# A change to a kernel

A Trainium2 kernel in raw Bass. Each change is traced through the code before it is run; then its result is given, and at the end why.

## The inputs

From the reference program:

~~~python
D_MODEL = 1024
BATCH = 1
SEQ = 1024
DEPTH = 2
HEAD_DIM = 64
N_RET_HEADS = 6
N_GM_HEADS = 4
N_FOX_HEADS = 6
D_RET = N_RET_HEADS * HEAD_DIM
D_GM = N_GM_HEADS * HEAD_DIM
D_FOX = N_FOX_HEADS * HEAD_DIM
D_MIX = D_RET + D_GM + D_FOX
CHUNK = 128
D_FF = 2816
CONV_W = 3
ROPE_BASE = 10000.0
EPS = 1e-6
NEG_INF = -1e30
SPLIT_SIZES = (D_RET, D_RET, D_RET, D_RET, D_GM, D_GM, D_FOX, D_FOX, D_FOX, N_FOX_HEADS)
D_IN = sum(SPLIT_SIZES)
kernel_name = "hybrid_retention_gmlp_fox_block"
_drawn_inputs = setup_inputs
def setup_inputs(seed: int = 0) -> dict:
    key = jax.random.key(seed)
    ks = jax.random.split(key, 20)
    L, D = DEPTH, D_MODEL
    def nrm(k, shape, s):
        return jax.random.normal(k, shape, jnp.float32) * s
    return {
        "x": nrm(ks[0], (BATCH, SEQ, D), 1.0),
        "c": nrm(ks[1], (BATCH, D), 1.0),
        "ada_w": nrm(ks[2], (L, D, 6 * D), 0.5 * D ** -0.5),
        "ada_b": nrm(ks[3], (L, 6 * D), 0.02),
        "norm1_g": 1.0 + nrm(ks[4], (L, D), 0.02),
        "w_in": nrm(ks[5], (L, D, D_IN), D ** -0.5),
        "ret_norm_g": 1.0 + nrm(ks[6], (L, N_RET_HEADS, HEAD_DIM), 0.02),
        "gm_ln_g": 1.0 + nrm(ks[7], (L, D_GM), 0.02),
        "gm_ln_b": nrm(ks[8], (L, D_GM), 0.02),
        "gm_ws": nrm(ks[9], (L, N_GM_HEADS, CHUNK, CHUNK), CHUNK ** -0.5),
        "gm_bs": 1.0 + nrm(ks[10], (L, N_GM_HEADS, CHUNK), 0.02),
        "fox_qn_g": 1.0 + nrm(ks[11], (L, HEAD_DIM), 0.02),
        "fox_kn_g": 1.0 + nrm(ks[12], (L, HEAD_DIM), 0.02),
        "fox_bf": jax.random.uniform(ks[13], (L, N_FOX_HEADS), jnp.float32, 2.0, 6.0),
        "w_o": nrm(ks[14], (L, D_MIX, D), D_MIX ** -0.5),
        "norm2_g": 1.0 + nrm(ks[15], (L, D), 0.02),
        "w_up": nrm(ks[16], (L, D, 2 * D_FF), D ** -0.5),
        "conv_w": nrm(ks[17], (L, CONV_W, 2 * D_FF), CONV_W ** -0.5),
        "conv_b": nrm(ks[18], (L, 2 * D_FF), 0.02),
        "w_down": nrm(ks[19], (L, D_FF, D), D_FF ** -0.5),
    }
def setup_inputs(seed=0):
    import zlib
    import numpy as np
    out = dict(_drawn_inputs(seed))
    spreads = {}
    factors = {'norm1_g': 6.683,
     'ret_norm_g': 8.0,
     'gm_ln_g': 8.0,
     'gm_ln_b': 8.0,
     'gm_bs': 8.0,
     'fox_qn_g': 8.0,
     'fox_kn_g': 8.0,
     'norm2_g': 6.637,
     'conv_b': 7.145}
    for name, (base, spread) in spreads.items():
        noise = np.random.default_rng([zlib.crc32(name.encode()), seed]).standard_normal(out[name].shape)
        drawn = base * np.exp(spread * noise) if base else spread * noise
        out[name] = __import__('jax').numpy.asarray(drawn.astype(out[name].dtype))
    for name, factor in factors.items():
        out[name] = (out[name] * factor).astype(out[name].dtype)
    return out
~~~

## The kernel

This version passes the check below. Parts that the changes do not touch are left out, as marked.

~~~python
from contextlib import ExitStack
import concourse.bass as bass
from concourse import mybir
import numpy as np
F32 = mybir.dt.float32
F32R = mybir.dt.float32r
BF16 = mybir.dt.bfloat16
ALU = mybir.AluOpType
ACT = mybir.ActivationFunctionType
AX = mybir.AxisListType
P = 128
D = 1024
S = 1024
L = 2
KT = D // P
TT = S // P
# ... lines 17 to 20 left out
DG = GH * DH
FF = 2816
FT = FF // P
GROUPS = (6, 5)
EPS = 1e-6
MROW, CROW = 96, 64
C3 = 3 * P
CV = DG + 6
# ... lines 29 to 31 left out
class Tally:
    ORDER = (("norm1", 1), ("gm", 1), ("pair", PAIRS - 1), ("last", 1), ("wo", 1), ("norm2", 1))
    ROUND = (("upF", 1), ("upA", GROUPS[0] - 1), ("dnA", KT // 2), ("upB", GROUPS[1]), ("dnB", KT // 2))
    def __init__(self, sem, unit=1, before=0, rounds=2, **per_trip):
        per_trip.setdefault("last", per_trip.get("pair", 0))
        per_trip.setdefault("upF", per_trip.get("upA", 0))
        self.rounds = rounds
        self.sem, self.n, self.unit, self.before = sem, per_trip, unit, before
        self.start, at = {}, 0
        for phase, trips in self.ORDER:
            self.start[phase] = at
            at += trips * per_trip.get(phase, 0)
        self.head, at = at, 0
        for phase, trips in self.ROUND:
            self.start[phase] = at
            at += trips * per_trip.get(phase, 0)
        self.round = at
        self.layer = self.head + rounds * self.round
    def at(self, pos, k=0):
        l, phase = pos[0], pos[1]
        base = self.start[phase] + k + self.before
        v = l * (self.layer * self.unit)
        if phase in ("upF", "upA", "dnA", "upB", "dnB"):
            base += self.head
            if self.rounds == 2:
                base += pos[2] * self.round
            trip = pos[3]
        else:
            trip = pos[2] if len(pos) > 2 else 0
        if self.n.get(phase, 0):
            v = v + trip * (self.n[phase] * self.unit)
        return v + (base * self.unit + (self.unit == 1))
def units():
    return [(h, g, j, max(0, j - 4 * g) * P) for h in range(2) for g in range(2) for j in range(4 * g + 4)]
def build(nc, t):
    ctx = ExitStack()
    with ctx:
        base = (nc.sbuf_base + 63) // 64 * 64
        top = [base]
        def at(name, shape, dt, offset):
            return nc.alloc_sbuf_tensor_at(name, shape, dt, offset=offset)
        def put(name, shape, dt=F32):
            size = int(np.prod(shape[1:])) * (2 if dt == BF16 else 4)
# ... lines 75 to 80 stand in the diff
        mixr = at("mixr", [P, KT, S], F32, hlo_at)
        WCOL = KT * C3
        whi_at, wlo_at = [], []
        whi, wlo, wraw = [], [], []
        for b in range(2):
            whi_at.append(top[0])
# ... lines 87 to 111 left out
        dots = put("dots", [P, 48])
        dot = put("dot", [P, 2])
        adab = put("adab", [P, L, 48])
        n1g = put("n1g", [P, L, KT])
        n2g = put("n2g", [P, L, KT])
        mcol = put("mcol", [P, 48])
# ... lines 118 to 136 left out
        e_at = top[0]
# ... lines 138 to 146 left out
        vg = at("vg", [P, TT, DG], F32, e_at)
        ug = at("ug", [P, TT, DG], F32, e_at + 8192)
# ... lines 149 to 165 left out
        rkT = at("rkT", [P, S], F32, e_at + 28672)
        sil = at("sil", [P, S], F32, e_at + 32768)
        qd = [at(f"qd{i}", [P, P], F32, e_at + 18432 + 512 * i) for i in range(2)]
        end = e_at + 36864
        fmix = at("fmix", [P, S], F32, end)
        sc = [at(f"sc{i}", [P, 2 * P], F32, o) for i, o in enumerate((e_at + 19456, end + 4096))]
# ... lines 172 to 181 stand in the diff
        mixd = nc.dram_tensor("mixd", [KT, P, S], F32, kind="Internal").ap()
        cumd = nc.dram_tensor("cumd", [6, S], F32, kind="Internal").ap()
        def sem(name):
            return ctx.enter_context(nc.semaphore(name))
        updn = dict(upF=0, upA=1, upB=1)
        dn = dict(upF=1, dnA=1, dnB=1)
        full = [Tally(sem(f"full{b}"), **n) for b, n in enumerate([
            dict(gm=5, pair=8, wo=4, **updn),
            dict(gm=5, pair=8),
            dict(gm=3, pair=22, wo=4, **updn),
            dict(gm=2, pair=11),
            dict(gm=3, pair=21, **dn),
# ... lines 194 to 196 left out
        free = [Tally(sem(f"free{b}"), **n) for b, n in enumerate([
# ... lines 198 to 202 left out
            dict(gm=2, pair=9),
# ... lines 204 to 213 stand in the diff
        sq_done = Tally(sem("sq_done"), before=8, rounds=1, wo=8, dnB=2)
        acc_step = Tally(sem("acc_step"), before=8, rounds=1, wo=8, dnB=2)
        rstd_done = Tally(sem("rstd_done"), norm1=1, norm2=1)
        h_full = Tally(sem("h_full"), norm1=8, norm2=8)
        h_hi = Tally(sem("h_hi"), norm1=8, norm2=8, wo=8)
# ... lines 219 to 228 stand in the diff
        fg_scaled = Tally(sem("fg_scaled"), gm=1)
        prep = Tally(sem("prep"), norm1=9)
        v_gelu = Tally(sem("v_gelu"), gm=8)
        ln_step = Tally(sem("ln_step"), gm=26)
        ln_rs = Tally(sem("ln_rs"), gm=2)
# ... lines 234 to 236 left out
        gate_s = Tally(sem("gate_s"), gm=3)
        cum_out = Tally(sem("cum_out"), 16, gm=1)
        fq_in = Tally(sem("fq_in"), pair=8)
        rq_in = Tally(sem("rq_in"), pair=8)
        f_sq = Tally(sem("f_sq"), pair=1)
        f_ss = Tally(sem("f_ss"), pair=1)
        f_rs = Tally(sem("f_rs"), pair=2)
# ... lines 244 to 270 left out
        def start_at_one(eng, *tallies):
            for tally in tallies:
                eng.sem_inc(tally.sem, 1)
        def own(eng):
            eng.sem_inc(passed[eng.engine], 1)
        def banks(lead):
            return ps[:, lead:lead + 2, :].rearrange("p b c -> p (b c)")
        def chunk(buf, cols, k):
            return buf[:, 0:k * cols].rearrange("p (k c) -> p k c", k=k)
        def mlp_phases(eng, l, j, up, down, between=None):
            for n, (phase_up, phase_dn) in enumerate((("upA", "dnA"), ("upB", "dnB"))):
# ... lines 282 to 287 left out
                if between is not None and n == 1 and j == 1:
                    between(l)
                with eng.Fori(0, KT // 2 - 1) as o:
# ... lines 291 to 301 stand in the diff
                sp.dma_start(dst.ap(), t[name]).then_inc(const_in, 16)
# ... lines 303 to 319 stand in the diff
                def pair(pos, p):
# ... lines 321 to 324 left out
                    sp.dma_start(chunk(wraw[0], C3, KT), t["w_mix"][l, 2 * p]).then_inc(w_raw[0].sem, 16)
                    sp.wait_ge(full[6].sem, full[6].at(pos))
                    own(sp)
                    sp.dma_start(chunk(wgraw, P, KT), t["w_gate"][l, p]).then_inc(wg_raw.sem, 16)
# ... lines 329 to 348 left out
                for k in MIX_EARLY:
# ... lines 350 to 375 stand in the diff
                            own(sp)
                            sp.wait_ge(full[4 + 2 * b].sem, full[4 + 2 * b].at(pos))
                            own(sp)
# ... lines 379 to 386 stand in the diff
            start_at_one(pool, prep, ws_mask)
            pool.memset(maskb.ap(), 0.0).then_inc(mask_zero, 1)
            pool.memset(maskT.ap(), 0.0).then_inc(mask_zero, 1)
            pool.dma_start(condb.ap(), t["c"].partition_broadcast(P)).then_inc(c_in.sem, 16)
# ... lines 391 to 396 left out
            with pool.Fori(0, L) as l:
                n1 = (l, "norm1")
# ... lines 399 to 446 left out
                    pool.wait_ge(cum_out.sem, cum_out.at((l, "pair", 0)))
# ... lines 448 to 470 left out
                pool.dma_start(condo.ap(), t["c"].partition_broadcast(P)).then_inc(c_in.sem, 16)
                pool.wait_ge(pv_done.sem, pv_done.at(wo))
# ... lines 473 to 479 stand in the diff
            pool.wait_ge(free[4].sem, free[4].at(end))
# ... lines 481 to 485 left out
        def _(pe):
# ... lines 487 to 490 left out
            def tokens(b, cols, pos, n0):
                hi, lo = chunk(whi[b], cols, KT), chunk(wlo[b], cols, KT)
# ... lines 493 to 511 left out
            def norm(pos, acc, sq):
                pe.wait_ge(free[6].sem, free[6].at(pos))
                pe.wait_ge(free[7].sem, free[7].at(pos))
                pe.wait_ge(acc_step.sem, acc_step.at(pos))
                for s in range(2):
                    pe.matmul(ps[:, 6 + s, :], ones.ap(), acc[:, s * HALF:(s + 1) * HALF], start=True, stop=False)
                pe.wait_ge(sq_done.sem, sq_done.at(pos))
                for s in range(2):
                    mm = pe.matmul(ps[:, 6 + s, :], ones.ap(), sq[1][:, s * HALF:(s + 1) * HALF], start=False, stop=True)
                mm.then_inc(full[6].sem, 1)
            start_at_one(pe, *full, pv_done, y_done, sc_second)
            pe.wait_ge(const_in, 16 * NCONST)
            pe.wait_ge(mask_set, 2)
# ... lines 525 to 535 stand in the diff
                        mm = three(ps[:, i, 0:CV], hhi[:, k, i * P:(i + 1) * P], hlo[:, k, i * P:(i + 1) * P],
                                   hi[:, k, :], lo[:, k, :], k == 0, k == KT - 1)
# ... lines 538 to 572 left out
                    pe.wait_ge(prep.sem, prep.at((l, "norm1"), 9))
# ... lines 574 to 680 left out
                for o in range(KT):
                    lead = 2 * (o % 2)
                    b, c, first, cols = ((0, o, 0, C3), (1, o - 3, 0, C3), (0, o - 6, 4, 2 * P))[o // 3]
                    pe.wait_ge(free[lead].sem, free[lead].at(wo, o // 2))
                    if o % 3 == 0:
                        pe.wait_ge(w_lo[b].sem, w_lo[b].at(wo, first + 4))
                    def ready(k):
                        pe.wait_ge(h_lo.sem, h_lo.at(wo, MIX_ORDER.index(k) + 1))
                    features(lead, chunk(whi[b], cols, KT)[:, :, c * P:(c + 1) * P],
                             chunk(wlo[b], cols, KT)[:, :, c * P:(c + 1) * P], hhi, hlo, MIX_ORDER, ready if o == 0 else None)
                norm((l, "norm2"), acc2, sq2)
# ... lines 692 to 698 stand in the diff
                            if lead == 0:
                                features(*w[b])
                        if lead:
                            for k in range(KT):
                                pe.wait_ge(h_lo.sem, h_lo.at((l, "norm2"), k + 1))
                                for b in range(2):
                                    features(*w[b], part=(k,), done=(k == KT - 1))
                    def down(pos, n, o, following):
                        for b in range(2):
                            pe.wait_ge(w_lo[b].sem, w_lo[b].at(pos, 1))
                            pe.wait_ge(free[4 + 2 * b].sem, free[4 + 2 * b].at(pos))
                            def ready(k):
                                pe.wait_ge(g_lo.sem, g_lo.at((l, ("upF", "upB")[n], j, 0), k + 1))
# ... lines 712 to 715 left out
        def _(act):
            def split_hi(b, pos, pieces, size, k=0, raw=0):
                act.wait_ge(w_raw[b].sem, w_raw[b].at(pos, raw + 1))
# ... lines 719 to 724 stand in the diff
                act.activation(rstd.ap(), banks(6), ACT.Ln, scale=1.0 / D, bias=epsc.ap()).then_inc(free[6].sem, 1)
                act.wait_ge(free[6].sem, free[6].at(pos, 1))
                act.activation(rstd.ap(), rstd.ap(), ACT.Exp, scale=-0.5).then_inc(rstd_done.sem, 1)
                for k in range(KT):
# ... lines 729 to 747 stand in the diff
                    act.wait_ge(full[i].sem, full[i].at(gm, 1))
                    act.activation(vg[:, i, :], ps[:, i, 0:DG], ACT.Gelu_apprx_tanh).then_inc(v_gelu.sem, 1)
                for i in range(TT):
                    act.wait_ge(full[i % 2].sem, full[i % 2].at(gm, i // 2 + 2))
                    act.activation(ug[:, i, :], ps[:, i % 2, 0:DG], ACT.Gelu_apprx_tanh).then_inc(free[i % 2].sem, 1)
                    if i == 3:
                        act.wait_ge(ln_step.sem, ln_step.at(gm, 16))
                        act.activation(lnrs.ap(), lnmv[:, :, 1], ACT.Ln, bias=epsc.ap()).then_inc(ln_rs.sem, 1)
# ... lines 756 to 771 left out
                    act.wait_ge(prep.sem, prep.at((l, "norm1"), 9))
# ... lines 773 to 789 left out
                    act.wait_ge(fg_scaled.sem, fg_scaled.at((l, "gm"), 1))
# ... lines 791 to 832 left out
                act.copy(hhi[:, MIX_ORDER[7], :], ry.ap()).then_inc(h_hi.sem, 1)
                act.wait_ge(c_in.sem, c_in.at(wo, 1))
                act.activation(condo.ap(), condo.ap(), ACT.Silu).then_inc(cond_done.sem, 1)
                for o in range(KT):
                    act.wait_ge(free[2 * (o % 2)].sem, free[2 * (o % 2)].at(wo, o // 2 + 1))
                    if o >= 2:
                        act.wait_ge(acc_step.sem, acc_step.at(wo, o))
# ... lines 840 to 846 stand in the diff
                for j in range(2):
# ... lines 848 to 857 stand in the diff
                                act.wait_ge(g_lo.sem, g_lo.at(pos))
                            act.activation(y.ap(), banks(lead + 2 * b), ACT.Identity, bias=cb[:, bass.ds(f, 1), b],
# ... lines 860 to 872 stand in the diff
                                split_block(b, following)
                        for b in range(2 * n * j):
                            act.wait_ge(free[4 + 2 * b].sem, free[4 + 2 * b].at(pos, 1))
                            act.wait_ge(acc_step.sem, acc_step.at(pos, b))
                            act.activation(sq1[b].ap(), x[:, bass.ds(2 * o + b, 1), :].rearrange("p a s -> p (a s)"),
                                           ACT.Square).then_inc(sq_done.sem, 1)
                    mlp_phases(act, l, j, up, down)
        @block.vector
        def _(dve):
            def split_lo(b, pos, pieces, size, k=0):
                n = size // pieces
                for i in range(pieces):
                    dve.wait_ge(w_hi[b].sem, w_hi[b].at(pos, k + i + 1))
# ... lines 886 to 891 stand in the diff
                for k in range(KT + 1):
                    if k < KT:
                        if k >= 2:
                            dve.wait_ge(h_lo.sem, h_lo.at(pos, k - 1))
                        dve.scalar_tensor_tensor(hf[k % 2].ap(), x[:, k, :], mcol[:, scale + k:scale + k + 1], rstd.ap(),
                                                 ALU.mult, ALU.mult).then_inc(h_full.sem, 1)
                    if k > 0:
                        m = k - 1
                        dve.wait_ge(h_hi.sem, h_hi.at(pos, m + 1))
                        dve.scalar_tensor_tensor(hlo[:, m, :], hf[m % 2].ap(), mcol[:, shift + m:shift + m + 1],
                                                 hhi[:, m, :].bitcast(F32), ALU.add, ALU.subtract).then_inc(h_lo.sem, 1)
            def add_squares(acc, slot, step_pos, k, sq_pos, n):
                dve.wait_ge(sq_done.sem, sq_done.at(sq_pos, n))
                dve.wait_ge(acc_step.sem, acc_step.at(step_pos, k - 1))
# ... lines 906 to 923 stand in the diff
                dve.wait_ge(sq_done.sem, k + 2)
                dve.wait_ge(acc_step.sem, k + 2)
                dve.tensor_tensor(acc1.ap(), acc1.ap(), sq1[k % 2].ap(), ALU.add).then_inc(acc_step.sem, 1)
            with dve.Fori(0, L) as l:
                n1 = (l, "norm1")
# ... lines 929 to 942 stand in the diff
                    dve.wait_ge(v_gelu.sem, v_gelu.at(gm, i + 1))
                    dve.tensor_copy(fl[:, i, :], ps[:, i, DG:CV]).then_inc(free[i].sem, 1)
                    dve.bn_stats(lnst[:, i, :], vg[:, i, :]).then_inc(ln_step.sem, 1)
# ... lines 946 to 949 left out
                dve.wait_ge(ln_rs.sem, ln_rs.at(gm, 2))
# ... lines 951 to 980 left out
                def pair(pos, p, following, last):
                    dve.wait_ge(wg_hi.sem, wg_hi.at(pos, 1))
                    dve.tensor_tensor(wglo.ap(), wgraw.ap(), wghi[:, :].bitcast(F32), ALU.subtract).then_inc(wg_lo.sem, 1)
                    dve.wait_ge(prep.sem, prep.at((l, "norm1"), 9))
# ... lines 985 to 1038 left out
                    for n, (h, g) in enumerate(((0, 0), (0, 1), (1, 0), (1, 1))):
# ... lines 1040 to 1042 left out
                        if n:
                            before = (free[6].sem, free[6].at(pos, 2)), (free[7].sem, free[7].at(pos, 1)), \
# ... lines 1045 to 1081 left out
                    if last:
                        for n, k in enumerate(MIX_ORDER[:7]):
                            dve.wait_ge(h_hi.sem, h_hi.at(following, n + 1))
                            raw = fmix.ap() if n == 6 else mixr[:, k, :]
# ... lines 1086 to 1096 left out
                pair((l, "last"), PAIRS - 1, wo, True)
                dve.wait_ge(h_hi.sem, h_hi.at(wo, 8))
# ... lines 1099 to 1104 stand in the diff
                    dve.wait_ge(full[lead].sem, full[lead].at(wo, o // 2 + 1))
                    dve.scalar_tensor_tensor(x[:, o, :], banks(lead), mcol[:, 16 + o:17 + o], x[:, o, :], ALU.mult, ALU.add)\
                        .then_inc(free[lead].sem, 1)
                    if o == 4:
# ... lines 1109 to 1139 stand in the diff
                                w = cw[:, bass.ds(f, 1), b, 2 - tap:3 - tap].rearrange("p a b -> p (a b)")
                                dve.scalar_tensor_tensor(y[:, tap:S], banks(lead + 2 * b)[:, 0:S - tap], w, y[:, tap:S],
# ... lines 1142 to 1148 stand in the diff
                        dve.tensor_tensor(ya.ap(), ya.ap(), yb.ap(), ALU.mult).then_inc(g_full.sem, 1)
                        dve.wait_ge(g_hi.sem, g_hi.at(pos, 1))
                        dve.tensor_tensor(glo[:, bass.ds(i, 1), :].rearrange("p a s -> p (a s)"), ya.ap(),
# ... lines 1152 to 1157 stand in the diff
                            dve.wait_ge(free[4 + 2 * b].sem, free[4 + 2 * b].at(pos))
# ... lines 1159 to 1174 stand in the diff
                                add_squares(acc1, sq1[1], pos, 3, pos, 2)
# ... lines 1176 to 1179 left out
def tables():
# ... lines 1181 to 1189 left out
    blocks = np.zeros((P, P), f)
    blocks[:DH, :DH] = blocks[DH:, DH:] = 1.0
    pair = lambda a: np.repeat(a.reshape(PAIRS, 2), DH, axis=1)
# ... lines 1193 to 1200 left out
def layout(v):
    c = np.ascontiguousarray
    cols = lambda a: c(a.reshape(L, -1, P).transpose(2, 0, 1))
# ... lines 1204 to 1207 left out
    ug, vg = w[:, :, u0:u0 + DG], w[:, :, u0 + DG:u0 + 2 * DG]
    f0 = u0 + 2 * DG
    qf, kf, vf = (w[:, :, f0 + n * df:f0 + (n + 1) * df] for n in range(3))
    ff = w[:, :, f0 + 3 * df:]
    parts = lambda a: c(a.reshape(L, KT, P, -1).transpose(0, 2, 1, 3))
    wo = v["w_o"]
# ... lines 1214 to 1218 left out
    mix += [parts(wo[:, :, 0:C3]), parts(wo[:, :, C3:2 * C3])]
    up = v["w_up"].reshape(L, KT, P, 2, FT, P).transpose(0, 4, 3, 2, 1, 5)
    down = v["w_down"].reshape(L, 2, sum(GROUPS), P, KT, P)
    down = down.transpose(0, 1, 4, 3, 2, 5)
    ada = v["ada_w"].transpose(0, 2, 1).reshape(L, 48, P, D)
# ... lines 1224 to 1232 stand in the diff
        w_up=c(up), w_dnA=c(down[:, :, :, :, :GROUPS[0]]), w_dnB=c(down[:, :, :, :, GROUPS[0]:]),
        conv_w=c(v["conv_w"].reshape(L, 3, 2, FT, P).transpose(0, 4, 3, 2, 1)),
        conv_b=c(v["conv_b"].reshape(L, 2, FT, P).transpose(0, 3, 2, 1)),
        ret_g=c(v["ret_norm_g"].reshape(L, PAIRS, P).transpose(0, 2, 1)),
        fox_g=c(np.stack([v["fox_qn_g"], v["fox_kn_g"]], axis=2)),
# ... lines 1238 to 1254 left out
~~~

## The check

Each version is built for the chip and then run in the instruction-level simulator with its race detector on. The run must end, and the outputs must be finite and agree with the reference within bounds. A version can fail by a data race, a semaphore race, a deadlock, NaN or inf, wrong values, a read of memory that it has not written, or a refusal by the build. The simulator fills memory that was never written with NaN and refuses most reads of bytes that still belong to an earlier tile.

## Change 1, to the kernel above

~~~diff
--- before.py
+++ after.py
@@ -75,6 +75,7 @@
             o = top[0]
             top[0] = o + (size + 31) // 32 * 32
             return at(name, shape, dt, o)
+        hhi_at = top[0]
         hhi = put("hhi", [P, KT, S], F32R)
         hlo_at = top[0]
         hlo = put("hlo", [P, KT, S], F32R)
@@ -172,10 +173,17 @@
         mrow = at("mrow", [16, P], F32, end + 4096)
         assert end + 5120 <= nc.sbuf_usable_end, (end + 5120, nc.sbuf_usable_end)
         condb = at("condb", [P, D], F32, e_at)
-        adat = [at(f"adat{i}", [P, D], F32, e_at + 4096 * (i + 1)) for i in range(4)]
+        adat = [at(f"adat{i}", [P, 4, D], F32, hhi_at + 16384 * i) for i in range(4)]
         condo = at("condo", [P, D], F32, g_at)
         adao = [at(f"adao{i}", [P, D], F32, o) for i, o in enumerate((g_at + 4096, *(e_at + 24576 + 4096 * i for i in range(3))))]
-        condm = at("condm", [P, D], F32, whi_at[0] + 8192)
+        condm = at("condm", [P, D], F32, wlo_at[1] + 8192)
+        fhi = at("fhi", [P, P * KT], F32R, whi_at[0] + 8192)
+        flo = at("flo", [P, P * KT], F32R, wlo_at[0] + 8192)
+        fraw = at("fraw", [P, P * KT], F32, wlo_at[0] + 8192)
+        ghi_at = 4 * (KT * C3 - KT * CV)
+        gvhi = at("gvhi", [P, KT * CV], F32R, whi_at[0] + ghi_at)
+        gvlo = at("gvlo", [P, KT * CV], F32R, wlo_at[0] + ghi_at)
+        gvraw = at("gvraw", [P, KT * CV], F32, wlo_at[0] + ghi_at)
         adam = [at(f"adam{i}", [P, D], F32, wlo_at[i] + 4096) for i in range(2)]
         ps = ctx.enter_context(nc.psum_tensor("ps", [P, 8, HALF], F32))
         xs = nc.dram_tensor("xs", [KT, P, S], F32, kind="Internal").ap()
@@ -204,10 +212,13 @@
             dict(norm1=1, gm=2, pair=2, norm2=1, **dn),
             dict(gm=1, pair=1)])]
         blocks = dict(upA=1, dnA=1, upB=1, dnB=1)
-        w_raw = [Tally(sem("w_raw0"), 16, gm=1, pair=1, wo=2, **blocks),
+        w_raw = [Tally(sem("w_raw0"), 16, pair=1, wo=2, **blocks),
                  Tally(sem("w_raw1"), 16, gm=1, pair=1, wo=1, **blocks)]
-        w_hi = [Tally(sem("w_hi0"), gm=4, pair=4, wo=8, **blocks), Tally(sem("w_hi1"), gm=4, pair=4, wo=4, **blocks)]
-        w_lo = [Tally(sem("w_lo0"), gm=4, pair=4, wo=8, **blocks), Tally(sem("w_lo1"), gm=4, pair=4, wo=4, **blocks)]
+        w_hi = [Tally(sem("w_hi0"), pair=4, wo=8, **blocks), Tally(sem("w_hi1"), gm=4, pair=4, wo=4, **blocks)]
+        w_lo = [Tally(sem("w_lo0"), pair=4, wo=8, **blocks), Tally(sem("w_lo1"), gm=4, pair=4, wo=4, **blocks)]
+        gv_raw = Tally(sem("gv_raw"), 16, before=1, norm2=1)
+        gv_hi = Tally(sem("gv_hi"), before=4, norm2=4)
+        gv_lo = Tally(sem("gv_lo"), before=4, norm2=4)
         wg_raw = Tally(sem("wg_raw"), 16, pair=1)
         wg_hi = Tally(sem("wg_hi"), pair=1)
         wg_lo = Tally(sem("wg_lo"), pair=1)
@@ -219,10 +230,10 @@
         h_lo = Tally(sem("h_lo"), norm1=8, norm2=8, wo=8)
         c_in = Tally(sem("c_in"), 16, before=1, wo=1, norm2=1)
         cond_done = Tally(sem("cond_done"), before=1, wo=1, norm2=1)
-        ada_in = [Tally(sem(f"ada_in{i}"), 16, before=6, wo=6, dnA=int(i < 2), dnB=int(i == 1)) for i in range(4)]
-        ada_dot = Tally(sem("ada_dot"), before=24, wo=24, dnA=2, dnB=1)
-        dot_kept = Tally(sem("dot_kept"), dnA=2, dnB=1)
-        mod_ready = Tally(sem("mod_ready"), norm1=2, wo=2)
+        ada_in = [Tally(sem(f"ada_in{i}"), 16, before=1, wo=8, dnA=int(i == 0), dnB=int(i == 1)) for i in range(4)]
+        ada_dot = Tally(sem("ada_dot"), before=16, wo=32, dnA=1, dnB=1)
+        dot_kept = Tally(sem("dot_kept"), dnA=1, dnB=1)
+        mod_ready = Tally(sem("mod_ready"), norm1=2, wo=3)
         x_saved = Tally(sem("x_saved"), 16, norm1=8)
         x_back = Tally(sem("x_back"), 16, wo=8)
         par_in = Tally(sem("par_in"), 16, norm1=9)
@@ -291,11 +302,14 @@
                     down((l, phase_dn, j, o), n, o, (l, phase_dn, j, o + 1))
                 o = KT // 2 - 1
                 down((l, phase_dn, j, o), n, o, (l, "upB", j, 0) if n == 0 else (l, "upF", 1, 0) if j == 0 else None)
-        def ada_tile_of(j, n, o, i):
-            return 12 * j + (2 * o + i if n == 0 else 8 + o)
+        def block_of(regular, first, b, pos):
+            return (first if pos[1] == "upF" and b == 0 else regular[b]), P
         block = ctx.enter_context(nc.Block())
         @block.sync
         def _(sp):
+            for g in range(4):
+                sp.dma_start(adat[g].ap(), t["ada_next"][L - 1, 4 * g:4 * g + 4].rearrange("n p d -> p n d"))\
+                    .then_inc(ada_in[g].sem, 16)
             for k, name in enumerate(("ident", "ones", "bones", "cos", "sin", "decay", "qdec", "kdec", "cdec")):
                 dst = dict(ident=ident, ones=ones, bones=bones, cos=cos, sin=sin, decay=decay, qdec=qdec,
                            kdec=kdec, cdec=cdec)[name]
@@ -303,17 +317,11 @@
             sp.dma_start(n1g.ap(), t["norm1_g"]).then_inc(const_in, 16)
             sp.dma_start(n2g.ap(), t["norm2_g"]).then_inc(const_in, 16)
             sp.dma_start(adab.ap(), t["ada_b"]).then_inc(const_in, 16)
-            for n in range(24):
-                if n >= 4:
-                    sp.wait_ge(ada_dot.sem, n - 2)
-                sp.dma_start(adat[n % 4].ap(), t["ada_next"][L - 1, n]).then_inc(ada_in[n % 4].sem, 16)
+            sp.dma_start(chunk(gvraw, CV, KT), t["w_gv_next"][L - 1]).then_inc(gv_raw.sem, 16)
             with sp.Fori(0, L) as l:
                 n1 = (l, "norm1")
                 sp.wait_ge(ada_dot.sem, ada_dot.at(n1))
                 own(sp)
-                sp.wait_ge(full[4].sem, full[4].at(n1))
-                own(sp)
-                sp.dma_start(chunk(wraw[0], CV, KT), t["w_gv"][l]).then_inc(w_raw[0].sem, 16)
                 sp.wait_ge(full[6].sem, full[6].at(n1))
                 own(sp)
                 sp.dma_start(chunk(wraw[1], DG, KT), t["w_gu"][l]).then_inc(w_raw[1].sem, 16)
@@ -350,26 +358,30 @@
                     sp.dma_start(mixr[:, k, :], mixd[k]).then_inc(mix_in.sem, 16)
                 sp.wait_ge(r_mix.sem, r_mix.at(pos))
                 own(sp)
-                for n in range(24):
+                for n in range(32):
                     if n >= 4:
                         sp.wait_ge(ada_dot.sem, ada_dot.at(pos, n - 3))
                         own(sp)
                     sp.dma_start(adao[n % 4].ap(), t["ada_rest"][l, n]).then_inc(ada_in[n % 4].sem, 16)
-                    if n == 9:
+                    if n == 16:
                         sp.wait_ge(full[0].sem, full[0].at(pos, 2))
                         own(sp)
                         sp.dma_start(chunk(wraw[0], 2 * P, KT), t["w_o2"][l]).then_inc(w_raw[0].sem, 16)
-                sp.wait_ge(full[2].sem, full[2].at((l, "norm2")))
-                own(sp)
                 for j in range(2):
                     def up(pos, n, i, following):
                         f = j * sum(GROUPS) + n * GROUPS[0] + i
                         for b in range(2):
-                            sp.wait_ge(full[2 * b].sem, full[2 * b].at(pos))
-                            own(sp)
-                            sp.wait_ge(full[4 + 2 * b].sem, full[4 + 2 * b].at(pos))
-                            own(sp)
-                            sp.dma_start(chunk(wraw[b], P, KT), t["w_up"][l, f, b]).then_inc(w_raw[b].sem, 16)
+                            if pos[1] == "upF" and j == 0:
+                                sp.wait_ge(full[2].sem, full[2].at((l, "wo"), 3))
+                                own(sp)
+                            else:
+                                sp.wait_ge(full[2 * b].sem, full[2 * b].at(pos))
+                                own(sp)
+                                down_pos = (l, "upF", j, 0) if n == 0 and b == 0 else pos
+                                sp.wait_ge(full[4 + 2 * b].sem, full[4 + 2 * b].at(down_pos))
+                                own(sp)
+                            sp.dma_start(chunk(*block_of(wraw, fraw, b, pos), KT), t["w_up"][l, f, b])\
+                                .then_inc(w_raw[b].sem, 16)
                     def down(pos, n, o, following):
                         for b in range(2):
                             sp.wait_ge(full[2 * b].sem, full[2 * b].at(pos))
@@ -379,8 +391,9 @@
                             sp.dma_start(chunk(wraw[b], P, GROUPS[n]), t[("w_dnA", "w_dnB")[n]][l, j, 2 * o + b]).then_inc(w_raw[b].sem, 16)
                         sp.wait_ge(ada_dot.sem, ada_dot.at(pos))
                         own(sp)
-                        for i in range(n, 2):
-                            sp.dma_start(adam[i].ap(), t["ada_next"][l, ada_tile_of(j, n, o, i)]).then_inc(ada_in[i].sem, 16)
+                        sp.dma_start(adam[n].ap(), t["ada_next"][l, 8 * j + 4 * n + o]).then_inc(ada_in[n].sem, 16)
+                        if n * j == 1 and following is None:
+                            sp.dma_start(chunk(gvraw, CV, KT), t["w_gv_next"][l]).then_inc(gv_raw.sem, 16)
                     mlp_phases(sp, l, j, up, down)
         @block.gpsimd
         def _(pool):
@@ -473,7 +486,7 @@
                 own(pool)
                 for k in range(KT):
                     pool.dma_start(x[:, k, :], xs[k]).then_inc(x_back.sem, 16)
-                pool.wait_ge(full[0].sem, full[0].at(wo, 2))
+                pool.wait_ge(full[2].sem, full[2].at(wo, 3))
                 own(pool)
                 pool.dma_start(condm.ap(), t["c"].partition_broadcast(P)).then_inc(c_in.sem, 16)
             end = (L, "norm1")
@@ -525,11 +538,11 @@
             with pe.Fori(0, L) as l:
                 norm((l, "norm1"), acc1, sq1)
                 gm = (l, "gm")
-                hi, lo = chunk(whi[0], CV, KT), chunk(wlo[0], CV, KT)
+                hi, lo = chunk(gvhi, CV, KT), chunk(gvlo, CV, KT)
                 for k in range(KT):
                     pe.wait_ge(h_lo.sem, h_lo.at((l, "norm1"), k + 1))
                     if k % 2 == 0:
-                        pe.wait_ge(w_lo[0].sem, w_lo[0].at(gm, k // 2 + 1))
+                        pe.wait_ge(gv_lo.sem, gv_lo.at(gm, k // 2 - 3))
                     for i in range(TT):
                         if k == 0:
                             pe.wait_ge(free[i].sem, free[i].at(gm))
@@ -692,7 +705,8 @@
                 for j in range(2):
                     def up(pos, n, i, following):
                         lead = 4 if pos[1] == "upF" else 0
-                        w = [(lead + 2 * b, chunk(whi[b], P, KT), chunk(wlo[b], P, KT), hhi, hlo, range(KT)) for b in range(2)]
+                        w = [(lead + 2 * b, chunk(*block_of(whi, fhi, b, pos), KT), chunk(*block_of(wlo, flo, b, pos), KT), hhi, hlo,
+                              range(KT)) for b in range(2)]
                         for b in range(2):
                             pe.wait_ge(w_lo[b].sem, w_lo[b].at(pos, 1))
                             pe.wait_ge(free[lead + 2 * b].sem, free[lead + 2 * b].at(pos))
@@ -719,6 +733,11 @@
                 n = size // pieces
                 for i in range(pieces):
                     act.copy(whi[b][:, i * n:(i + 1) * n], wraw[b][:, i * n:(i + 1) * n]).then_inc(w_hi[b].sem, 1)
+            def split_gv_hi(l):
+                act.wait_ge(gv_raw.sem, gv_raw.at((l, "gm")))
+                n = KT * CV // 4
+                for i in range(4):
+                    act.copy(gvhi[:, i * n:(i + 1) * n], gvraw[:, i * n:(i + 1) * n]).then_inc(gv_hi.sem, 1)
             def norm(pos, shift, before_stats):
                 before_stats()
                 act.wait_ge(full[6].sem, full[6].at(pos, 1))
@@ -729,19 +748,20 @@
                     act.wait_ge(h_full.sem, h_full.at(pos, k + 1))
                     act.activation(hhi[:, k, :], hf[k % 2].ap(), ACT.Identity, bias=mcol[:, shift + k:shift + k + 1])\
                         .then_inc(h_hi.sem, 1)
-            start_at_one(act, *w_hi, wg_hi, sq_done, rstd_done, h_hi, v_gelu, ln_rs, gate_s, fq_in, rq_in, f_sq, f_rs,
+            start_at_one(act, *w_hi, gv_hi, wg_hi, sq_done, rstd_done, h_hi, v_gelu, ln_rs, gate_s, fq_in, rq_in, f_sq, f_rs,
                          r_sq, r_rs, y_lin, y_silu, g_hi, cond_done)
             act.wait_ge(c_in.sem, 16)
             act.activation(condb.ap(), condb.ap(), ACT.Silu).then_inc(cond_done.sem, 1)
             act.wait_ge(x_in, 16)
             act.wait_ge(once, 3)
+            split_gv_hi(0)
             for k in range(KT):
                 if k >= 2:
                     act.wait_ge(acc_step.sem, k + 1)
                 act.activation(sq1[k % 2].ap(), x[:, k, :], ACT.Square).then_inc(sq_done.sem, 1)
             with act.Fori(0, L) as l:
                 n1 = (l, "norm1")
-                norm(n1, 0, lambda: split_hi(0, (l, "gm"), 4, KT * CV))
+                norm(n1, 0, lambda: None)
                 gm = (l, "gm")
                 split_hi(1, gm, 4, KT * DG)
                 for i in range(TT):
@@ -840,7 +860,10 @@
                     act.activation(sq2[o % 2].ap(), x[:, o, :], ACT.Square).then_inc(sq_done.sem, 1)
                     if o == 3:
                         split_hi(0, wo, 4, KT * 2 * P, raw=1)
-                norm((l, "norm2"), 24, lambda: [split_hi(b, (l, "upF", 0, 0), 1, KT * P) for b in range(2)])
+                act.wait_ge(w_raw[0].sem, w_raw[0].at((l, "upF", 0, 0), 1))
+                act.copy(fhi.ap(), fraw.ap()).then_inc(w_hi[0].sem, 1)
+                split_hi(1, (l, "upF", 0, 0), 1, KT * P)
+                norm((l, "norm2"), 24, lambda: None)
                 act.wait_ge(c_in.sem, c_in.at((l, "norm2"), 1))
                 act.activation(condm.ap(), condm.ap(), ACT.Silu).then_inc(cond_done.sem, 1)
                 act.wait_ge(par_in.sem, par_in.at(n1, 9))
@@ -848,10 +871,14 @@
                     def split_block(b, pos):
                         if pos is not None:
                             g = {"upF": KT, "upA": KT, "upB": KT, "dnA": GROUPS[0], "dnB": GROUPS[1]}[pos[1]]
-                            split_hi(b, pos, 1, g * P)
+                            act.wait_ge(w_raw[b].sem, w_raw[b].at(pos, 1))
+                            hi, raw = block_of(whi, fhi, b, pos)[0], block_of(wraw, fraw, b, pos)[0]
+                            act.copy(hi[:, 0:g * P], raw[:, 0:g * P]).then_inc(w_hi[b].sem, 1)
                     def up(pos, n, i, following):
                         f = j * sum(GROUPS) + n * GROUPS[0] + i
                         lead = 4 if pos[1] == "upF" else 0
+                        if lead:
+                            split_block(0, following)
                         for b, y in enumerate((ya, yb)):
                             act.wait_ge(full[lead + 2 * b].sem, full[lead + 2 * b].at(pos, 1))
                             if b == 0:
@@ -860,13 +887,16 @@
                                            scale=cw[:, bass.ds(f, 1), b, 2:3].rearrange("p a b -> p (a b)"))\
                                 .then_inc(y_lin.sem, 1)
                             if b == 0:
-                                split_block(b, following)
+                                if not lead:
+                                    split_block(b, following)
                                 act.wait_ge(free[lead].sem, free[lead].at(pos, 1))
                                 act.activation(ya.ap(), ya.ap(), ACT.Silu).then_inc(y_silu.sem, 1)
                         act.wait_ge(g_full.sem, g_full.at(pos, 1))
                         act.copy(ghi[:, bass.ds(i, 1), :].rearrange("p a s -> p (a s)"), ya.ap()).then_inc(g_hi.sem, 1)
                         split_block(1, following)
                     def down(pos, n, o, following):
+                        if following is None:
+                            split_gv_hi(l + 1)
                         for b in range(2):
                             if following is not None:
                                 act.wait_ge(full[4 + 2 * b].sem, full[4 + 2 * b].at(pos, 1))
@@ -886,6 +916,12 @@
                     c = slice(i * n, (i + 1) * n)
                     dve.tensor_tensor(wlo[b][:, c], wraw[b][:, c], whi[b][:, c].bitcast(F32), ALU.subtract)\
                         .then_inc(w_lo[b].sem, 1)
+            def split_gv_lo(l):
+                n = KT * CV // 4
+                for i in range(4):
+                    c = slice(i * n, (i + 1) * n)
+                    dve.wait_ge(gv_hi.sem, gv_hi.at((l, "gm"), i - 3))
+                    dve.tensor_tensor(gvlo[:, c], gvraw[:, c], gvhi[:, c].bitcast(F32), ALU.subtract).then_inc(gv_lo.sem, 1)
             def norm(pos, shift, scale, before_stats):
                 before_stats()
                 dve.wait_ge(rstd_done.sem, rstd_done.at(pos, 1))
@@ -906,18 +942,20 @@
                 dve.tensor_tensor(acc.ap(), acc.ap(), slot.ap(), ALU.add).then_inc(acc_step.sem, 1)
             start_at_one(dve, *free, *w_lo, wg_lo, acc_step, h_full, h_lo, mod_ready, fg_scaled, ln_step, gate_v, f_ss, f_norm,
                          neg_max, den_inv, rot_step, qd_done, r_mix, st_half, y_cv, g_full, g_lo)
-            start_at_one(dve, ada_dot, dot_kept)
+            start_at_one(dve, gv_lo, ada_dot, dot_kept)
             dve.memset(epsc.ap(), EPS).then_inc(once, 1)
             dve.memset(state[0].ap(), 0.0).then_inc(once, 1)
             dve.memset(state[1].ap(), 0.0).then_inc(once, 1)
             dve.memset(fss.ap(), 0.0).then_inc(once, 1)
             dve.wait_ge(cond_done.sem, 2)
-            for n in range(24):
-                dve.wait_ge(ada_in[n % 4].sem, 16 * (n // 4 + 1))
-                dve.tensor_tensor_reduce(adat[n % 4].ap(), adat[n % 4].ap(), condb.ap(), 1.0, 0.0, ALU.mult, ALU.add,
-                                         dots[:, n:n + 1]).then_inc(ada_dot.sem, 1)
+            for n in range(16):
+                if n % 4 == 0:
+                    dve.wait_ge(ada_in[n // 4].sem, 16)
+                dve.tensor_tensor_reduce(adat[n // 4][:, n % 4, :], adat[n // 4][:, n % 4, :], condb.ap(), 1.0, 0.0,
+                                         ALU.mult, ALU.add, dots[:, n:n + 1]).then_inc(ada_dot.sem, 1)
+            split_gv_lo(0)
             dve.wait_ge(const_in, 16 * NCONST)
-            dve.wait_ge(ada_dot.sem, 25)
+            dve.wait_ge(ada_dot.sem, 17)
             dve.wait_ge(mask_set, 2)
             dve.memset(acc1.ap(), 0.0).then_inc(acc_step.sem, 1)
             for k in range(KT - 1):
@@ -929,14 +967,14 @@
                 dve.wait_ge(free[4].sem, free[4].at(n1))
                 dve.wait_ge(free[6].sem, free[6].at(n1))
                 dve.wait_ge(dot_kept.sem, dot_kept.at(n1))
-                dve.tensor_tensor(mcol[:, 0:24], dots[:, 0:24], adab[:, bass.ds(l, 1), 0:24].rearrange("p a c -> p (a c)"),
+                dve.tensor_tensor(mcol[:, 0:16], dots[:, 0:16], adab[:, bass.ds(l, 1), 0:16].rearrange("p a c -> p (a c)"),
                                   ALU.add).then_inc(mod_ready.sem, 1)
                 dve.wait_ge(mod_ready.sem, mod_ready.at(n1, 1))
                 dve.scalar_tensor_tensor(mcol[:, 8:16], mcol[:, 8:16], 1.0,
                                          n1g[:, bass.ds(l, 1), :].rearrange("p a c -> p (a c)"), ALU.add, ALU.mult)\
                     .then_inc(mod_ready.sem, 1)
                 dve.wait_ge(mod_ready.sem, mod_ready.at(n1, 2))
-                norm(n1, 0, 8, lambda: split_lo(0, (l, "gm"), 4, KT * CV))
+                norm(n1, 0, 8, lambda: None)
                 gm = (l, "gm")
                 split_lo(1, gm, 4, KT * DG)
                 for i in range(TT):
@@ -1099,6 +1137,17 @@
                 dve.tensor_tensor(hlo[:, MIX_ORDER[7], :], ry.ap(), hhi[:, MIX_ORDER[7], :].bitcast(F32), ALU.subtract)\
                     .then_inc(h_lo.sem, 1)
                 dve.memset(acc2.ap(), 0.0).then_inc(acc_step.sem, 1)
+                def modulation(n0, n1):
+                    for n in range(n0, n1):
+                        dve.wait_ge(ada_in[n % 4].sem, ada_in[n % 4].at(wo, n // 4 + 1))
+                        dve.tensor_tensor_reduce(adao[n % 4].ap(), adao[n % 4].ap(), condo.ap(), 1.0, 0.0, ALU.mult, ALU.add,
+                                                 dots[:, 16 + n:17 + n]).then_inc(ada_dot.sem, 1)
+                dve.wait_ge(cond_done.sem, cond_done.at(wo, 1))
+                modulation(0, KT)
+                dve.wait_ge(ada_dot.sem, ada_dot.at(wo, KT))
+                dve.tensor_tensor(mcol[:, 16:24], dots[:, 16:24],
+                                  adab[:, bass.ds(l, 1), 16:24].rearrange("p a c -> p (a c)"), ALU.add).then_inc(mod_ready.sem, 1)
+                dve.wait_ge(mod_ready.sem, mod_ready.at(wo, 1))
                 dve.wait_ge(x_back.sem, x_back.at(wo, 8))
                 for o in range(KT):
                     lead = 2 * (o % 2)
@@ -1109,31 +1158,34 @@
                         split_lo(0, wo, 4, KT * 2 * P, k=4)
                     if o > 0:
                         add_squares(acc2, sq2[(o - 1) % 2], wo, o + 1, wo, o)
-                    if o == 0:
-                        dve.wait_ge(cond_done.sem, cond_done.at(wo, 1))
-                    for n in range(4 * o, min(4 * o + 4, 24)):
-                        dve.wait_ge(ada_in[n % 4].sem, ada_in[n % 4].at(wo, n // 4 + 1))
-                        dve.tensor_tensor_reduce(adao[n % 4].ap(), adao[n % 4].ap(), condo.ap(), 1.0, 0.0, ALU.mult, ALU.add,
-                                                 dots[:, 24 + n:25 + n]).then_inc(ada_dot.sem, 1)
+                    modulation(KT + 4 * o, min(KT + 4 * o + 4, 32))
                     if o == 6:
-                        dve.wait_ge(ada_dot.sem, ada_dot.at(wo, 24))
+                        dve.wait_ge(ada_dot.sem, ada_dot.at(wo, 32))
                         dve.tensor_tensor(mcol[:, 24:48], dots[:, 24:48],
                                           adab[:, bass.ds(l, 1), 24:48].rearrange("p a c -> p (a c)"), ALU.add)\
                             .then_inc(mod_ready.sem, 1)
-                        dve.wait_ge(mod_ready.sem, mod_ready.at(wo, 1))
+                        dve.wait_ge(mod_ready.sem, mod_ready.at(wo, 2))
                         dve.scalar_tensor_tensor(mcol[:, 32:40], mcol[:, 32:40], 1.0,
                                                  n2g[:, bass.ds(l, 1), :].rearrange("p a c -> p (a c)"), ALU.add, ALU.mult)\
                             .then_inc(mod_ready.sem, 1)
-                dve.wait_ge(mod_ready.sem, mod_ready.at(wo, 2))
-                norm((l, "norm2"), 24, 32, lambda: [split_lo(b, (l, "upF", 0, 0), 1, KT * P) for b in range(2)])
+                dve.wait_ge(mod_ready.sem, mod_ready.at(wo, 3))
+                dve.wait_ge(w_hi[0].sem, w_hi[0].at((l, "upF", 0, 0), 1))
+                dve.tensor_tensor(flo.ap(), fraw.ap(), fhi[:, :].bitcast(F32), ALU.subtract).then_inc(w_lo[0].sem, 1)
+                split_lo(1, (l, "upF", 0, 0), 1, KT * P)
+                norm((l, "norm2"), 24, 32, lambda: None)
                 for j in range(2):
                     def split_block(b, pos):
                         if pos is not None:
                             g = {"upF": KT, "upA": KT, "upB": KT, "dnA": GROUPS[0], "dnB": GROUPS[1]}[pos[1]]
-                            split_lo(b, pos, 1, g * P)
+                            dve.wait_ge(w_hi[b].sem, w_hi[b].at(pos, 1))
+                            hi, lo, raw = (block_of(*x, b, pos)[0] for x in ((whi, fhi), (wlo, flo), (wraw, fraw)))
+                            dve.tensor_tensor(lo[:, 0:g * P], raw[:, 0:g * P], hi[:, 0:g * P].bitcast(F32), ALU.subtract)\
+                                .then_inc(w_lo[b].sem, 1)
                     def up(pos, n, i, following):
                         f = j * sum(GROUPS) + n * GROUPS[0] + i
                         lead = 4 if pos[1] == "upF" else 0
+                        if lead:
+                            split_block(0, following)
                         for b, y in enumerate((ya, yb)):
                             dve.wait_ge(y_lin.sem, y_lin.at(pos, b + 1))
                             for tap in (1, 2):
@@ -1142,7 +1194,7 @@
                                                          ALU.mult, ALU.add).then_inc((y_cv, free[lead + 2 * b])[tap - 1].sem, 1)
                                 if tap == 1:
                                     dve.wait_ge(y_cv.sem, y_cv.at(pos, b + 1))
-                            if b == 0:
+                            if b == 0 and not lead:
                                 split_block(b, following)
                         dve.wait_ge(y_silu.sem, y_silu.at(pos, 1))
                         dve.wait_ge(free[lead + 2].sem, free[lead + 2].at(pos, 1))
@@ -1152,6 +1204,15 @@
                                           ghi[:, bass.ds(i, 1), :].rearrange("p a s -> p (a s)").bitcast(F32), ALU.subtract).then_inc(g_lo.sem, 1)
                         split_block(1, following)
                     def down(pos, n, o, following):
+                        dve.wait_ge(cond_done.sem, cond_done.at((l, "norm2"), 1))
+                        dve.wait_ge(ada_in[n].sem, ada_in[n].at(pos, 1))
+                        dve.wait_ge(dot_kept.sem, dot_kept.at(pos))
+                        dve.tensor_tensor_reduce(adam[n].ap(), adam[n].ap(), condm.ap(), 1.0, 0.0, ALU.mult, ALU.add,
+                                                 dot[:, 0:1]).then_inc(ada_dot.sem, 1)
+                        dve.wait_ge(ada_dot.sem, ada_dot.at(pos, 1))
+                        dve.tensor_copy(dots[:, bass.ds(8 * j + 4 * n + o, 1)], dot[:, 0:1]).then_inc(dot_kept.sem, 1)
+                        if following is None:
+                            split_gv_lo(l + 1)
                         for b in range(2):
                             dve.wait_ge(full[4 + 2 * b].sem, full[4 + 2 * b].at(pos, 1))
                             xo = x[:, bass.ds(2 * o + b, 1), :].rearrange("p a s -> p (a s)")
@@ -1159,16 +1220,6 @@
                             dve.scalar_tensor_tensor(xo, banks(4 + 2 * b), mcol[:, bass.ds(2 * o + (40 + b), 1)], xo,
                                                      ALU.mult, ALU.add).then_inc(free[4 + 2 * b].sem, 1)
                             split_block(b, following)
-                        if j == 0 and n == 0 and isinstance(o, int) is False:
-                            dve.wait_ge(cond_done.sem, cond_done.at((l, "norm2"), 1))
-                        for i in range(n, 2):
-                            dve.wait_ge(ada_in[i].sem, ada_in[i].at(pos, 1))
-                            dve.wait_ge(dot_kept.sem, dot_kept.at(pos, i - n))
-                            dve.tensor_tensor_reduce(adam[i].ap(), adam[i].ap(), condm.ap(), 1.0, 0.0, ALU.mult, ALU.add,
-                                                     dot[:, i:i + 1]).then_inc(ada_dot.sem, 1)
-                            dve.wait_ge(ada_dot.sem, ada_dot.at(pos, i - n + 1))
-                            dve.tensor_copy(dots[:, bass.ds(ada_tile_of(j, n, o, i), 1)], dot[:, i:i + 1])\
-                                .then_inc(dot_kept.sem, 1)
                         if n * j == 1:
                             add_squares(acc1, sq1[0], pos, 2, pos, 1)
                             if following is not None:
@@ -1224,9 +1275,9 @@
     return dict(
         x=c(v["x"][0].T.reshape(KT, P, S).transpose(1, 0, 2)),
         c=c(v["c"][0]),
-        ada_next=c(np.roll(ada[:, :24], -1, axis=0)), ada_rest=c(ada[:, 24:]), ada_b=cols(v["ada_b"]),
+        ada_next=c(np.roll(ada[:, :16], -1, axis=0)), ada_rest=c(ada[:, 16:]), ada_b=cols(v["ada_b"]),
         norm1_g=cols(v["norm1_g"]), norm2_g=cols(v["norm2_g"]),
-        w_gv=parts(np.concatenate([vg, ff], axis=2)), w_gu=parts(ug),
+        w_gv_next=np.roll(parts(np.concatenate([vg, ff], axis=2)), -1, axis=0), w_gu=parts(ug),
         w_mix=c(np.stack(mix, axis=1)),
         w_gate=c(np.stack([parts(gr[:, :, p * P:(p + 1) * P]) for p in range(PAIRS)], axis=1)),
         w_o2=parts(wo[:, :, 2 * C3:]),
~~~

### Trace

1. Hunks in diff order.
 - `hhi_at` is recorded.
 - `adat` becomes four 16384-byte tiles over hhi/hlo. `condm` moves to `wlo_at[1] + 8192`. New views are `fhi/flo/fraw` at byte 8192 and `gvhi/gvlo/gvraw` at `ghi_at` of slot 0.
 - `w_raw/w_hi/w_lo[0]` lose gm; `gv_raw/gv_hi/gv_lo` are added; `ada_in`, `ada_dot`, `dot_kept` and `mod_ready` are recounted.
 - `block_of` is added. The SP prologue is reordered, the gv load leaves the layer head, and the adao loop runs to 32.
 - The SP wait `full[2].at((l, "norm2"))` goes away and the `up` waits change. One adam tile is loaded per down trip, and the next gv load comes at the last one.
 - Pool waits `full[2].at(wo, 3)` for condm.
 - PE reads gv tiles and the upF tiles.
 - ACT and DVE gain the gv splits, upF splits and earlier `split_block(0)`; DVE gains `modulation`.
 - The host tables are rolled and re-split at 16.

2. Sizes. C3 = 384 and KT = 8, so a slot is 8·384·4 = 12288 bytes. With DG = 256 (4 heads of 64), CV = 262, `ghi_at` = 4·(3072−2096) = 3904 and gv covers 3904..12288. An up block is 4096 bytes, so f covers 8192..12288. Each adat tile is 4·1024·4 = 16384 bytes; four cover 65536, which is hhi plus hlo at 32768 each. The first ACT write to hhi follows `h_full`, which DVE raises after the sixteen dots. That reuse is ordered.

3. Are the gv semaphores right? `gv_raw.at((l,"gm"))` = 16l + 16: the prologue load gives 16, and each layer's last down gives 16 more. `gv_hi` waits with k = i−3 give 2..5 at l = 0, matching a start at one plus four increments. PE uses k//2−3, which is 2..5 for k = 0..6. Counts agree.

4. Ada counts. `ada_in.at(wo, n//4+1)` at l = 0 for n = 0 is 32: one prologue load plus one. In dnA, tile 0 at j = 0, o = 0 gives 16·(8+1+1) = 160, the tenth load. `ada_dot` per layer is 32 + 2·(4+4) = 48 and the code raises 32 + 16. The dots column `8*j + 4*n + o` covers 0..15 once. `mod_ready` raises 2 + 3. These close.

5. Can the adao loop deadlock? SP at n = 16 waits for 13 dots, and dot 12 belongs to DVE o = 1. It loads tile 16, then waits `full[0].at(pos, 2)` (o = 0, 2 done), which needs only DVE's release of o = 0. DVE o = 2 wants tiles 16..19; tile 19 needs 16 dots, all done at o = 1. No cycle appears.

6. Could the fraw load share `w_raw[0]` with the w_o2 load still in flight? SP at n = 31 waits for 28 dots. Dot 27 is in DVE o = 4, after `split_lo(0, wo, 4, KT * 2 * P, k=4)`, which waited on ACT's split of w_o2. The w_o2 load has landed by then.

7. condm at `wlo_at[1] + 8192`: slot 1 serves o = 3, 4, 5 in wo. `full[2]` rises at o = 1, 3, 5, 7, so `at(wo, 3)` means o = 5 done, and matmuls complete in program order. The slot is free. The fraw load (slot 0, bytes 8192 up) and the slot 1 load use the same wait; w_o2 is 8·256·4 = 8192 bytes, so fraw misses it.

8. The removed wait is `full[2].at((l, "norm2"))`, which covered all four odd outputs, o = 7 included. What now keeps the first upA load off slot 0? For j = 0, upA, b = 0, the else branch runs `sp.wait_ge(full[2 * b].sem, full[2 * b].at(pos))` with b = 0. `full[0]` has wo=4 and upF=0, so upA trip 0 needs the four even outputs 0, 2, 4, 6.
 Next, `down_pos = (l, "upF", j, 0) if n == 0 and b == 0 else pos`: `full[4]` is `dict(gm=3, pair=21, **dn)` with no wo or norm2 entry, so that value is already reached at the end of the pairs.
 The earlier SP waits reach only o = 5, plus 28 dots from DVE o = 4. The b = 1 wait on `full[2].at(pos)`, which does include o = 7, comes after the b = 0 load.

9. Who still reads slot 0? PE's table `(0, o - 6, 4, 2 * P)` gives o = 7 b = 0, c = 1, cols = 256: it reads columns 128..255 of every k row from `whi[0]` and `wlo[0]`. Rows are 1024 bytes, so k = 0..3 lie in bytes 0..4096. The upA load is `chunk(wraw[0], P, KT)`, bytes 0..4096.
 The line placing `wraw` is left out. The printed lists hold only `whi_at` and `wlo_at`; the new raw views share bytes with their lo views; and SP has always waited on PE's full counts before loading raw. All this places `wraw[0]` on `wlo[0]`.

10. Timing of that overlap: o = 6 raises `full[0]` to the needed value, and o = 7 starts after DVE released o = 5. It runs 8 k-steps of split products on two halves, dozens of 512-column matmuls. The load has no other wait after o = 6. The Trainium skill, on DMA, says engines do not wait on semaphores themselves; only the issuing sequencer does, and SP's waits have passed. So the DMA write to `wlo[0]` and PE's o = 7 read are unordered, and they overlap in practice.

11. A second suspicion on the same line is `w_raw[0]`. For j = 1, upF and upA trip 0 wait for the same `full[0]` and `full[4]` values, so both b = 0 loads can be in flight on one semaphore. The DMA page says two such loads can fill each other's count. Nothing on SP waits for fraw to land, so this is a semaphore hazard also. At j = 0 it is possible too, but the fraw load was issued one output earlier.

12. Remaining places. The gv load at the last dnB follows `ada_dot.at(pos)`, covering adam[0] at 4096..8192, and the upB reads are covered by the full[0] wait; dnB uses only 2560 bytes. The new copies and subtracts are SBUF operations of forms already used.

13. Weighing: the write into slot 0 during o = 7 is met first, in layer 0's wo phase, on any usual schedule. The shared `w_raw[0]` count follows behind that load's own data. Forecast: the race detector reports an SBUF data race between the first upA weight load and PE's last output-projection matmuls.

Verdict before the run: it fails with a data race (chance of passing: 6 in 100).

### Result

The version failed with a data race.

~~~text
RaceCondition: Single-core race (core 0)
WRITE(wraw0_55) without proper synchronization with prior op READ(wlo0_54) which is PE instruction #2615, but this WRITE is only synchronized with PE instructions through #2603. The current op is SDMA packets on HWDGE queue of SP (qSPDynamicHW) engines 0,1,2,3,4,5,6,7,8,9,10,11,12,13,14,15 (#70 on engine 0).
Prior Instruction I-4683 :  PE Matmult out=[dt.float32@ps_set+1536:[[4096, 128], [1, 512]]] in=[dt.float32r@hhi_49_set+1536:[[8192, 128], [1, 512]], dt.float32r@wlo0_54_set+384:[[3072, 128], [1, 128]]] start_tensor_calc=False stop_tensor_calc=False tile_size=(128, 128) tile_position=(0, 0) 
Current Instruction I-668 :  SP DMACopy out=[dt.float32@wraw0_55_set:[[3072, 128], [1, 1024]], R64[SP_bcreg0_lo:SP_bcreg0_hi]] in=[dt.float32@in_w_up_set:R[SP_tmp_666][[1024, 128], [1, 1024]], R64[SP_bcreg0_lo:SP_bcreg0_hi]] queue=qSPDynamicHW mode=Copy oob_is_err=True cce_op=AluOpType.bypass single_packet=False ant_dge_precooked=True  update:S[w_raw0]+=16
~~~

## Trying a fix

Steps 8 to 10 found it. Offset 384 in `wlo0` is 256 + 128: row k = 1, second column block, o = 7, into bank 3 (1536 / 512). The first upA write needs `full[2].at((l, "norm2"))` beforehand. Step 11's shared `w_raw[0]` count also needs ordering, for both j.

~~~diff
--- before.py
+++ after.py
@@ -383,4 +383,10 @@
                             sp.dma_start(chunk(*block_of(wraw, fraw, b, pos), KT), t["w_up"][l, f, b])\
                                 .then_inc(w_raw[b].sem, 16)
+                        if pos[1] == "upF":
+                            sp.wait_ge(w_raw[0].sem, w_raw[0].at(pos, 1))
+                            own(sp)
+                            if j == 0:
+                                sp.wait_ge(full[2].sem, full[2].at((l, "norm2")))
+                                own(sp)
                     def down(pos, n, o, following):
                         for b in range(2):
~~~

Both upF loads stay early, while the first upA load now follows o = 7 and the landing of `fraw`. Its increments therefore come after those counted by ACT's upF wait. Neither new wait depends on the upA load, so no cycle appears, and no count or address changes. The remaining risk is a hidden fault in the moved `gv` or `adam` tiles, or in left-out lines; the printed counts and byte ranges close. Chance of passing: 80 in 100.

The patched version passed the check.

The run confirms that both waits together pass the check; it tested neither wait alone, and the patched version was not run on a chip. The wait on `full[2]` cures the reported race. The wait on `w_raw[0]` orders the shared count at both j, a fault that no message had shown. It gives up having the `fraw` load and the first upA load in flight together; the early upF loads stay. The printed lines show no other place to mend.

## Why change 1 failed

The deciding rule comes from the code's counts and the message: a load may not overwrite bytes before the last matmul that reads them is waited for. The passing kernel waited on `full[2].at((l, "norm2"))` before any up load, which covers all four odd outputs; change 1 removed it.

The second fault, which no run reported, has its own rule. Where two loads share a semaphore, the increment that a wait did not count must be ordered after that wait or after the increments that it counted. Before the change, upA waited on `full[4].at(pos)`, which counts the upF matmuls and so follows ACT's wait for the upF load. The line with `down_pos` took that order away for b = 0.

A chip would likely be harmed by the overwrite (not run). The Trainium skill's architecture page calls unsynchronised access to shared memory a real hazard, and o = 7 streams about 48 matmuls of 512 columns.

The trace in hindsight. Step 8 decided it: even outputs alone release the load, while slot 0 still serves o = 7. Step 9 placed `wraw[0]` on `wlo[0]` although the placing line is left out; the message settles that. Steps 8 to 10 match the reported pair.

Step 11's shared `w_raw[0]` was never shown by a run of its own: the first message reports no race on it. The code bears it out, since upF and upA trip 0 wait for equal values at j = 1, and at j = 0 none of SP's waits before the first upA load follows the landing of `fraw`.

To carry over. When a change replaces one wait before a set of loads by per-load waits, list which trips each semaphore counts, and check that the last reader of the bytes that each load writes, here an odd output counted only on the other semaphore, is still waited for. Where two loads share a semaphore, check also that the later load's increments are still ordered after the wait that does not count them, or after the increments that this wait counts.
